# A change to a kernel

A Trainium2 kernel in raw Bass for eight cores. Each change is traced through the code before it is run; then its result is given, and at the end why.

## The inputs

From the reference program:

~~~python
D_MODEL = 1024
BATCH = 1
SEQ = 2048
DEPTH = 1
D_MIX = D_MODEL
D_CONV = D_MIX // 2
CONV_KERNEL = 31
D_GLA_V = D_MIX - D_CONV
D_GLA_K = D_GLA_V // 2
GLA_HEADS = 4
HEAD_K = D_GLA_K // GLA_HEADS
HEAD_V = D_GLA_V // GLA_HEADS
GATE_RANK = 16
GATE_TAU = 16.0
CHUNK = 64
D_FF = ((8 * D_MODEL + 3 * 256 - 1) // (3 * 256)) * 256
D_IN = 2 * D_CONV + 2 * D_GLA_K + 2 * D_GLA_V + GATE_RANK
EPS = 1e-6
kernel_name = "hybrid_conv_gla_adaln_block"
_drawn_inputs = setup_inputs
def setup_inputs(seed: int = 0) -> dict:
    key = jax.random.key(seed)
    ks = jax.random.split(key, 20)
    f32 = jnp.float32
    def nrm(k, shape, scale):
        return jax.random.normal(k, shape, f32) * scale
    return {
        "x": nrm(ks[0], (BATCH, SEQ, D_MODEL), 1.0),
        "c": nrm(ks[1], (BATCH, D_MODEL), 1.0),
        "w_ada": nrm(ks[2], (DEPTH, D_MODEL, 6 * D_MODEL), D_MODEL ** -0.5),
        "b_ada": nrm(ks[3], (DEPTH, 6 * D_MODEL), 0.02),
        "g_mix": 1.0 + nrm(ks[4], (DEPTH, D_MODEL), 0.02),
        "w_in": nrm(ks[5], (DEPTH, D_MODEL, D_IN), D_MODEL ** -0.5),
        "conv_w": nrm(ks[6], (DEPTH, CONV_KERNEL, D_CONV), CONV_KERNEL ** -0.5),
        "conv_b": nrm(ks[7], (DEPTH, D_CONV), 0.02),
        "ln_g": 1.0 + nrm(ks[8], (DEPTH, D_CONV), 0.02),
        "ln_b": nrm(ks[9], (DEPTH, D_CONV), 0.02),
        "w_a2": nrm(ks[10], (DEPTH, GATE_RANK, D_GLA_K), GATE_RANK ** -0.5),
        "b_a2": nrm(ks[11], (DEPTH, D_GLA_K), 0.02),
        "gla_norm_g": 1.0 + nrm(ks[12], (DEPTH, HEAD_V), 0.02),
        "w_out": nrm(ks[13], (DEPTH, D_MIX, D_MODEL), D_MIX ** -0.5),
        "g_ffn": 1.0 + nrm(ks[14], (DEPTH, D_MODEL), 0.02),
        "w_ffn_in": nrm(ks[15], (DEPTH, D_MODEL, 2 * D_FF), D_MODEL ** -0.5),
        "w_ffn_out": nrm(ks[16], (DEPTH, D_FF, D_MODEL), D_FF ** -0.5),
        "w_ada_final": nrm(ks[17], (D_MODEL, 2 * D_MODEL), D_MODEL ** -0.5),
        "b_ada_final": nrm(ks[18], (2 * D_MODEL,), 0.02),
        "g_final": 1.0 + nrm(ks[19], (D_MODEL,), 0.02),
    }
def setup_inputs(seed=0):
    import zlib
    import numpy as np
    out = dict(_drawn_inputs(seed))
    spreads = {}
    factors = {'g_mix': 4.868,
     'conv_b': 48.919,
     'ln_g': 64.0,
     'ln_b': 64.0,
     'b_a2': 8.0,
     'gla_norm_g': 8.0,
     'g_ffn': 15.584,
     'g_final': 9.499,
     'b_ada_final': 3.147}
    for name, (base, spread) in spreads.items():
        noise = np.random.default_rng([zlib.crc32(name.encode()), seed]).standard_normal(out[name].shape)
        drawn = base * np.exp(spread * noise) if base else spread * noise
        out[name] = __import__('jax').numpy.asarray(drawn.astype(out[name].dtype))
    for name, factor in factors.items():
        out[name] = (out[name] * factor).astype(out[name].dtype)
    return out
~~~

## The kernel

This version passes the check below. Parts that the changes do not touch are left out, as marked.

~~~python
from contextlib import ExitStack
import numpy as np
import concourse.bass as bass
from concourse import mybir
ALU = mybir.AluOpType
ACT = mybir.ActivationFunctionType
F32 = mybir.dt.float32
F32R = mybir.dt.float32r
U8 = mybir.dt.uint8
CORES = 8
P = 128
EPS = 1e-6
GATE_TAU = 16.0
C = 128
LEVELS = [64, 32, 16, 8, 4, 2, 1]
T, D = 2048, 1024
OWN = T // CORES
NCH = OWN // C
TAPS, DC = 31, 512
HALO = TAPS - 1
TH = HALO + OWN
KD = D // P
CT = DC // P
RANK, DK = 16, 256
KT = DK // P
HV, DV = 512, 128
HEADS = HV // DV
# ... lines 28 to 30 left out
PT = (T - OWN) // P
KA = RANK + DK
A = KT * NCH
W = 1024
# ... lines 35 to 39 left out
L = range(len(LEVELS))
# ... lines 41 to 44 left out
FIRST = (["a", "k0", "k1", "q0", "q1"] + [f"{s}{j}" for j in range(CT) for s in ("cg", "cv")]
         + [f"v{i}" for i in range(4)])
EARLIER = [n for i in range(PT + 1) for n in [f"xt{i}"] * (i < PT) + [f"xn{i - 1}"] * (i > 0)]
GATES = [f"og{j}" for j in range(CT)]
WOUT = [f"wo{k}" for k in range(KD)]
FFN = [f"{s}{f}" for f in range(FT) for s in ("ga", "up", "dn")]
STREAM = FIRST + EARLIER + GATES + WOUT + FFN
# ... lines 52 to 64 left out
BESIDE_TILE = {2: [("sc2", 6)], 3: [("sc2", 7)]} | {i: [("gt1", i - 4)] for i in range(4, 4 + KD - GT1_LATE)}
BESIDE_OUT = [("gt1", k) for k in range(KD - GT1_LATE, KD)]
BESIDE_FFN = {m * 6 + j: [(LATE[3 + m], 2 * j), (LATE[3 + m], 2 * j + 1)] for m in range(3) for j in range(KD // 2)}
FREED = ([(n + AHEAD + RAW, s) for n in sorted(BESIDE_OWN) for s in BESIDE_OWN[n]]
         + [(PLACE[f"xn{i}"] + RAW, s) for i in sorted(BESIDE_TILE) for s in BESIDE_TILE[i]]
# ... lines 70 to 79 stand in the diff
    NCOL += _n
class Line:
    def __init__(self, sem, names):
        self.sem, self.names, self.next = sem, list(names), 0
        self.at = {n: i + 1 for i, n in enumerate(self.names)}
    def done(self, instruction, name):
        assert self.names[self.next] == name, (self.names[self.next], name)
        self.next = (self.next + 1) % len(self.names)
        instruction.then_inc(self.sem, 1)
    def wait(self, engine, name, unit=0):
        value = unit * len(self.names) + self.at[name]
        if value > 0:
            engine.wait_ge(self.sem, value)
def build_program():
    nc = bass.Bass("TRN2", target_bir_lowering=False)
    def dram(name, shape, dtype=F32, kind="ExternalInput"):
        return nc.dram_tensor(name, shape, dtype, kind=kind).ap()
# ... lines 97 to 106 left out
    d_ada = dram("ada", [8, KD, P, D])
    d_rows = dram("rows", [5, P, D])
    d_win = dram("win", [len(FIRST) + len(GATES), P, W])
    d_xt = dram("xt", [PT, P, W])
    d_xn = dram("xn", [PT, P, W])
# ... lines 112 to 117 stand in the diff
        if name in FIRST:
            return d_win[FIRST.index(name)]
        return {"og": lambda: d_win[len(FIRST) + i], "xt": lambda: d_xt[i], "xn": lambda: d_xn[i],
                "wo": lambda: d_wout[i], "ga": lambda: d_wfi[i], "up": lambda: d_wfi[FT + i],
                "dn": lambda: d_wfo[i]}[s]()
    with ExitStack() as ctx:
        def sem(name):
            return ctx.enter_context(nc.semaphore(name))
# ... lines 126 to 128 left out
        class Region:
            end = 0
            def __init__(self, size):
                self.base = self.next = Region.end
                Region.end += (size + 63) // 64 * 64
                self.limit = Region.end
            def restart(self, at=0):
                self.next = self.base + at
                return self
            def put(self, name, shape, dtype=F32):
                size = int(np.prod(shape)) * (1 if dtype == U8 else 4)
                t = nc.alloc_sbuf_tensor_at(name, [P, *shape], dtype, offset=base + self.next)
                self.next += (size + 31) // 32 * 32
                assert self.next <= self.limit, (name, self.next, self.limit)
                return t
# ... lines 144 to 161 left out
        lo = Region(SPLIT * W * 4).put("lo", [SPLIT, W], F32R)
        r_wka = Region(KD * KA * 4)
# ... lines 164 to 174 left out
        r_xo = Region(KD * TH * 4)
        xo = r_xo.put("xo_sb", [KD, TH])
        sig = r_xo.restart().put("sig", [2, TH])
        cb = r_xo.put("cb", [KA])
        e_at = r_xo.put("e_at", [C])
        e_la = r_xo.put("e_la", [2, DK])
        e_tmp = r_xo.put("e_tmp", [DK])
        e_ksum = r_xo.put("e_ksum", [DK])
        crs = r_xo.put("crs", [OWN])
        h2t = r_xo.restart().put("h2t", [4, OWN])
# ... lines 185 to 191 stand in the diff
        sq = r_wka.restart().put("sq", [D])
        diag = r_wka.put("diag", [NCH, P])
        r_ht = Region(2 * KD * TH * 4)
        h_hi = r_ht.put("h_hi", [KD, TH], F32R)
        h_lo = r_ht.put("h_lo", [KD, TH], F32R)
# ... lines 197 to 201 left out
        r_lq = Region(28 * 1024)
        lev = r_lq.put("lev", [len(LEVELS), A * C])
        ql = r_lq.put("ql", [len(LEVELS), A, 2, C // 2])
# ... lines 205 to 210 stand in the diff
        gt1 = r_lq.put("gt1", [D])
        e_sqo = r_lq.restart(KD * HV * 4).put("e_sqo", [D])
        rows = r_lq.restart().put("rows_sb", [4, D])
        r_qd = Region(4096)
        qd = r_qd.put("qd", [A, 2, C])
# ... lines 216 to 226 left out
        st = r_sv.put("st", [NCH, HEADS, C])
# ... lines 228 to 230 left out
        sil = r_sv.restart().put("sil", [2, OWN])
        af = r_sv.put("af", [2, OWN])
        act_hi = r_sv.put("act_hi", [2, OWN], F32R)
        act_lo = r_sv.put("act_lo", [2, OWN], F32R)
        r_kn = Region(2048)
# ... lines 236 to 254 stand in the diff
        m_bank = [bank[4 + k // 2][:, k % 2 * DK:(k % 2 + 1) * DK] for k in range(KD)]
        out_bank = [[bank[4 + 2 * n + h] for h in range(2)] for n in range(NCH)]
        def vec(name, j=0):
            return vecs[:, COL[name] + j:COL[name] + j + 1]
# ... lines 259 to 269 left out
        loaded = [sem(f"loaded{s}") for s in range(RAW)]
        ada0_in = [sem(f"ada0_in{s}") for s in range(SLOTS0)]
# ... lines 272 to 282 stand in the diff
        gain_v = Line(sem("gain_v"), ["sc1", "gain1"] + [f"sh1-{b}" for b in range(KD // 2)] + ["sh_bc", "cb", "sh2", "sc2", "gain2"])
        xn_a = Line(sem("xn_a"), [f"sq{q}" for q in range(4)] + ["ln", "rstd"])
# ... lines 285 to 289 left out
        wk_v = Line(sem("wk_v"), [f"lo{k}" for k in range(KD)])
        cb_p = Line(sem("cb_p"), ["cb"])
        PROJ = [n for n in FIRST if n[0] != "v"] + [f"vn{n}" for n in range(NCH)]
        BY_V = [f"cv{j}" for j in range(CT)]
# ... lines 294 to 300 stand in the diff
        gl_v = Line(sem("gl_v"), ["min", "la"] + [f"cum{a}" for a in range(A)]
                    + [f"{s}{l}" for l in L for s in ("subq", "subk")] + ["kd"]
                    + [f"{s}{l}" for l in L for s in ("qa", "qb", "k")] + [f"pick{l}" for l in L]
                    + ["pickd0", "pickd1"])
        qd_p = Line(sem("qd_p"), ["qd"])
        ep_t, ep_z, ep_r = (sem(f"ep_{n}") for n in ("turned", "gate", "sums"))
# ... lines 307 to 309 left out
        ev_g = Line(sem("ev_g"), ["min", "la"])
        es_p = sem("es_ksum")
# ... lines 312 to 319 stand in the diff
                     + [n for m in LATE[3:] for n in [f"{m}-lo"] + [f"{m}-{h}" for h in range(2)]] + ["gf"])
        row_a = Line(sem("row_a"), LATE[3:])
        ln_p = Line(sem("ln_p"), ["mean", "v"])
        ln_v = Line(sem("ln_v"), ["c01", "c23", "sum"] + [f"d{j}" for j in range(CT)] + ["q01", "q23", "squares"]
                    + [f"{s}{j}" for s in ("n", "lo") for j in range(CT)])
        ln_a = Line(sem("ln_a"), [f"q{j}" for j in range(CT)] + ["ln", "rstd"]
# ... lines 326 to 364 left out
        def _(sp):
            def stream(name):
                n = PLACE[name]
                if n >= RAW:
                    split(sp, STREAM[n - RAW])
                sp.dma_start(raw[:, n % RAW], source(name)).then_inc(loaded[n % RAW], 16)
            def matrices(s):
                m, k = SUMS[s]
                if s >= 2:
# ... lines 374 to 379 stand in the diff
                for k in range(KD):
                    n = m * KD + k
                    if n >= SLOTS0:
                        before = f"{M01[(n - SLOTS0) // KD]}{(n - SLOTS0) % KD}"
                        m0_v.wait(sp, before)
                    sp.dma_start(ada0[:, n % SLOTS0], d_ada[m, k]).then_inc(ada0_in[n % SLOTS0], 16)
            for n in range(2):
                stream(STREAM[n])
            for to, of in ((eye[:], d_eye), (later[:], d_later[0]), (upto[:], d_later[1]), (valid[:], d_valid),
                           (a2[0:RANK + 1, :], d_a2)):
                sp.dma_start(to, of).then_inc(const_in, 16)
            stream(STREAM[2])
            xn_p.wait(sp, "ss3")
            sp.dma_start(mask_in[:], d_masks).then_inc(masks_in, 16)
            for n in range(3, RAW):
                stream(STREAM[n])
            sp.dma_start(wka[:], d_wka).then_inc(wka_in, 16)
            for s in range(2):
                matrices(s)
# ... lines 399 to 406 stand in the diff
                while following < len(SUMS) and FREED[following - 2][0] <= n:
# ... lines 408 to 410 left out
            for name, n, columns in (("0", 0, slice(0, D)), ("10", 1, half(0)), ("11", 1, half(1))):
                out_v.wait(sp, name)
                sp.dma_start(d_out[chunk(n), columns], e_out[:, n, columns]).then_inc(out_done, 16)
# ... lines 414 to 419 stand in the diff
            m0_p.wait(pool, f"sh1-{KD // 2 - 1}")
            zero_p.done(pool.memset(ql[:], 0.0), "ql")
            set_v.wait(pool, "ksum")
            for i in range(PT + LAG):
                if 1 <= i <= PT:
                    j = i - 1
                    pool.wait_ge(e_gh, i)
                    if j == 0:
                        gl_v.wait(pool, f"pick{L[-1]}")
                    if j >= 2:
                        pool.wait_ge(ep_r, j)
                    pool.tensor_tensor(la_lo[:, j % 2], e_la[:, j % 2], la_hi[:, j % 2].bitcast(F32), ALU.subtract).then_inc(ep_gl, 1)
                if i == 1:
                    gl_p.wait(pool, "diag1")
# ... lines 434 to 436 left out
                if 2 <= i:
# ... lines 438 to 441 left out
                    pool.tensor_tensor(e_ksum[:], e_ksum[:], e_dec[:, j % 2], ALU.add).then_inc(es_p, 1)
# ... lines 443 to 450 left out
        def _(act):
# ... lines 452 to 457 left out
            def earlier_rstd(i, part):
                n = PLACE[f"xn{i}"]
                if part == 0:
# ... lines 461 to 463 left out
                    elif i == 2:
                        gl_p.wait(act, f"lev{L[-1]}")
# ... lines 466 to 472 left out
            def own_first_part(k):
                gain_v.wait(act, f"sh1-{k // 2}")
# ... lines 475 to 500 left out
            def fold(k0, k1):
                for k in range(k0, k1):
                    gain_v.wait(act, "gain1")
                    act.wait_ge(wka_in, 16)
                    wk_a.done(act.activation(wk_hi[:, k], wka[:, k], ACT.Copy, scale=mods["gain1"][:, k:k + 1]), f"hi{k}")
            def own_gate():
                gl_p.wait(act, "z")
# ... lines 508 to 512 left out
            def own_queries():
                proj_a.wait(act, "q1")
                zero_p.wait(act, "qd")
# ... lines 516 to 518 left out
            def own_decays():
# ... lines 520 to 522 left out
                for a in range(A):
                    c = slice(a * C, (a + 1) * C)
                    gl_a.done(act.activation(g_kd[:, c], g_cum[:, c], ACT.Exp, scale=-1.0,
                                             bias=g_cum[:, (a + 1) * C - 1:(a + 1) * C]), f"kdec{a}")
            def own_levels(part):
                ls = slice(0, 4) if part == 0 else slice(4, len(LEVELS))
                gl_v.wait(act, f"subk{3 if part == 0 else L[-1]}")
                gl_a.done(act.activation(lev[:, ls], lev[:, ls], ACT.Exp), f"lexp{part}")
            def own_kn():
                gl_p.wait(act, "kn")
                gl_a.done(act.activation(kn[:].rearrange("p a t -> p (a t)"), bank[5][:], ACT.Copy), "kn")
            def evacuate(name):
# ... lines 535 to 548 left out
                elif name[:2] == "cg":
                    j = int(name[2])
                    if j >= 2:
                        proj_v.wait(act, f"cv{j - 2}")
                    h_v.wait(act, f"lo{KD - 1}")
                    ins = act.activation(sig[:, j % 2], b[:, 0:TH], ACT.Sigmoid)
                else:
                    ins = act.activation(vn[:, int(name[2])], b[:], ACT.Copy)
# ... lines 557 to 568 stand in the diff
                act.wait_ge(ep_z, i + 1)
# ... lines 570 to 576 left out
            def conv_norm(step):
                if step == 0:
                    for j in range(CT):
                        ln_v.wait(act, f"d{j}")
                        ln_a.done(act.activation(csq[j], conv[:, j], ACT.Square), f"q{j}")
                elif step == 1:
                    ln_p.wait(act, "v")
                    ln_a.done(act.activation(crs[:], bank[3][:, OWN:2 * OWN], ACT.Ln, scale=1.0 / DC, bias=eps[:]), "ln")
                    ln_a.wait(act, "ln")
                    ln_a.done(act.activation(crs[:], crs[:], ACT.Exp, scale=-0.5), "rstd")
                else:
                    for j in range(CT):
                        ln_v.wait(act, f"n{j}")
                        ln_a.done(act.activation(conv[:, j], conv[:, j], ACT.Silu, scale=vec("ln_g", j), bias=vec("ln_b", j)),
                                  f"y{j}")
                    for j in range(CT):
                        ln_a.wait(act, f"y{j}")
                        gl_p.wait(act, f"lev{L[-1]}")
                        ln_a.done(act.activation(yc_hi[:, j], conv[:, j], ACT.Copy), f"hi{j}")
            for part in range(2):
# ... lines 597 to 602 stand in the diff
                if 1 <= i <= PT:
# ... lines 604 to 606 left out
                if 1 <= i <= PT:
                    ev_g.wait(act, "la", j)
                    if j >= 2:
                        act.wait_ge(ep_r, j)
# ... lines 611 to 616 left out
                if i < PT:
# ... lines 618 to 621 left out
                    act.activation(e_at[0:RANK, :], bank[i % 2][0:RANK, KA:KA + C], ACT.Copy).then_inc(e_aT, 1)
                if 1 <= i <= PT:
                    act.wait_ge(ep_r, i)
# ... lines 625 to 635 left out
            def row_rstd(line, of, n, m):
# ... lines 637 to 645 left out
                line.done(act.activation(n_rstd[:, m:m + 1], n_ssq[:, 2 * m + 1:2 * m + 2], ACT.Ln, scale=1.0 / D,
                                         bias=n_rstd[:, m:m + 1]), f"ln{n}")
                line.wait(act, f"ln{n}")
                line.done(act.activation(n_rstd[:, m:m + 1], n_rstd[:, m:m + 1], ACT.Exp, scale=-0.5), f"rstd{n}")
            def own_gate_out(j):
                through(act, f"og{j}")
# ... lines 652 to 671 stand in the diff
            for i in range(4):
# ... lines 673 to 699 left out
            for f in range(FT):
# ... lines 701 to 709 left out
                if f in ROW_STEPS[::2]:
# ... lines 711 to 716 left out
                    else:
                        sum_p.wait(act, f"{LATE[LATE.index(m) - 1]}-1")
# ... lines 719 to 726 left out
        def _(dve):
# ... lines 728 to 749 left out
            for k in range(KD - 1):
                mod_step(1, k, every, f"sh1{k}", f"sh1{k - 1}" if k else None)
                if k == 3:
# ... lines 753 to 755 left out
                    gain_v.wait(dve, "sc1")
                    gain_v.done(dve.scalar_tensor_tensor(mods["gain1"][:], mods["m_sc1"][:], 1.0,
                                                         vecs[:, COL["g_mix"]:COL["g_mix"] + KD], ALU.add, ALU.mult), "gain1")
                    gain_v.wait(dve, "gain1")
                    xn_a.wait(dve, "rstd")
                    for j in range(KD):
                        xr_v.done(dve.scalar_tensor_tensor(xo[:, j], xo[:, j], mods["gain1"][:, j:j + 1], xrs[:],
                                                           ALU.mult, ALU.mult), f"xr{j}")
# ... lines 764 to 772 left out
            for k in range(KD):
                h_a.wait(dve, f"hi{k}")
                gain_v.wait(dve, f"sh1-{k // 2}")
# ... lines 776 to 792 left out
                    wk_v.done(dve.scalar_tensor_tensor(wk_lo[:, k], wka[:, k], mods["gain1"][:, k:k + 1],
                                                       wk_hi[:, k].bitcast(F32), ALU.mult, ALU.subtract), f"lo{k}")
            def shift_products():
                cb_p.wait(dve, "cb")
                h_v.wait(dve, f"lo{KD - 1}")
                gain_v.done(dve.tensor_copy(cb[:], bank[7][:, 0:KA]), "cb")
# ... lines 799 to 808 left out
            def own_subtract(l0, l1):
                if l0 == 0:
                    gl_v.wait(dve, f"cum{A - 1}")
                    cb_p.wait(dve, "cb")
# ... lines 813 to 818 left out
            def own_kd():
                gl_a.wait(dve, f"kdec{A - 1}")
                proj_a.wait(dve, "q1")
                gl_v.done(dve.tensor_tensor(g_kd[:], g_kd[:], g_k[:], ALU.mult), "kd")
            def own_levels(l0, l1):
                zero_p.wait(dve, "ql")
# ... lines 825 to 836 left out
            def own_picks(l0, l1):
                if l0 == 0:
                    zero_p.wait(dve, "st")
                for l in range(l0, l1):
                    s = LEVELS[l]
                    gl_p.wait(dve, f"lev{l}")
# ... lines 843 to 847 left out
            def own_diagonal():
                gl_v.wait(dve, f"pick{L[-1]}")
                for n in range(NCH):
                    gl_p.wait(dve, f"diag{n}")
                    gl_v.done(dve.copy_predicated(st[:, n].rearrange("p h t -> p (h t)"), masks[:, len(LEVELS) * NM:
                                                  (len(LEVELS) + 1) * NM], bank[5 + n][:]), f"pickd{n}")
            def conv_input(name):
# ... lines 855 to 857 left out
                proj_a.wait(dve, f"cg{j}")
# ... lines 859 to 899 left out
            set_v.done(dve.memset(e_at[0:RANK + 1, :], 1.0), "eaT")
# ... lines 901 to 909 stand in the diff
                            ln_v.wait(dve, "c23")
                        ln_v.done(dve.tensor_tensor(to, *of, ALU.add), name)
                elif step == 0:
                    ln_p.wait(dve, "mean")
# ... lines 914 to 925 stand in the diff
                        ln_v.done(dve.tensor_tensor(conv[:, j], conv[:, j], crs[:], ALU.mult), f"n{j}")
                else:
                    for j in range(CT):
                        ln_a.wait(dve, f"hi{j}")
                        ln_v.done(dve.tensor_tensor(yc_lo[:, j], conv[:, j], yc_hi[:, j].bitcast(F32), ALU.subtract), f"lo{j}")
            def row_sum(to, name, h, b):
# ... lines 932 to 948 stand in the diff
                gain_v.wait(dve, "sc2")
                gain_v.done(dve.scalar_tensor_tensor(mods["gain2"][:], mods["m_sc2"][:], 1.0,
                                                     vecs[:, COL["g_ffn"]:COL["g_ffn"] + KD], ALU.add, ALU.mult), "gain2")
            def earlier_gate(i):
                gate = e_la[:, i % 2]
                if i >= 2:
# ... lines 955 to 974 stand in the diff
                    e_sq.wait(dve, "rstd", i)
# ... lines 976 to 979 left out
                    if i == 0:
                        gain_v.wait(dve, "cb")
                    dve.scalar_tensor_tensor(e_ka[:, i % 2], bank[i % 2][:, 0:KA], e_rstd[:, i:i + 1], cb[:],
                                             ALU.mult, ALU.add).then_inc(ev_ka, 1)
# ... lines 984 to 990 left out
                    second_part(f"og{i - PT + 1}")
# ... lines 992 to 999 stand in the diff
                    dve.scalar_tensor_tensor(e_dec[:, j % 2], e_ka[:, j % 2, RANK:KA], valid[:, j:j + 1], e_dec[:, j % 2],
                                             ALU.mult, ALU.mult).then_inc(ev_k, 1)
                if i < PT - 1:
# ... lines 1003 to 1010 stand in the diff
                    if j >= 2:
# ... lines 1012 to 1037 stand in the diff
                vector_step(m, k)
            for n in range(NCH):
                second_part(f"wo{5 + n}")
                s_a.wait(dve, f"rstd{n}")
                s_v.done(dve.tensor_scalar(rs[:, n], rs[:, n], vec("gla_g"), HEAD_K ** -0.5, ALU.mult, ALU.mult), f"g{n}")
                og_a.wait(dve, f"og{CT - 1}")
# ... lines 1044 to 1068 left out
            gain_v.wait(dve, "gain2")
            gain_v.wait(dve, "sh2")
# ... lines 1071 to 1091 left out
            for f in range(FT):
# ... lines 1093 to 1106 left out
                ff_v.done(dve.tensor_tensor(act_lo[:, f % 2], af[:, f % 2], act_hi[:, f % 2].bitcast(F32), ALU.subtract), "lo")
                for m, k in BESIDE_FFN.get(f, []):
                    vector_step(m, k)
                if f in ROW_STEPS[::2]:
                    m = LATE[3 + ROW_STEPS.index(f) // 2]
                    row_a.wait(dve, m)
                    if m != "gt2":
                        sum_p.wait(dve, f"{LATE[LATE.index(m) - 1]}-1")
# ... lines 1115 to 1140 left out
        def _(pe):
# ... lines 1142 to 1172 left out
            def project(name):
# ... lines 1174 to 1176 left out
                if p >= 4:
                    before = PROJ[p - 4]
                    (proj_v if before in BY_V else proj_a).wait(pe, before)
# ... lines 1180 to 1186 left out
            def own_gate():
                proj_a.wait(pe, "a")
                gain_v.wait(pe, f"sh1-{KD // 2 - 1}")
# ... lines 1190 to 1194 left out
            def shift_products():
                gain_v.wait(pe, "sh_bc")
# ... lines 1197 to 1201 left out
            def own_kn():
                gl_v.wait(pe, "kd")
                gain_v.wait(pe, f"sh1-{KD // 2 - 1}")
                for a in range(A):
                    ins = pe.transpose(bank[5][:, a * C:(a + 1) * C], g_kd[:, a * C:(a + 1) * C], eye[:])
                gl_p.done(ins, "kn")
            def own_level(l):
# ... lines 1209 to 1215 stand in the diff
                    gl_v.wait(pe, "min")
                    gl_a.wait(pe, "abs")
# ... lines 1218 to 1227 left out
            def own_diagonal():
                gl_a.wait(pe, "qb1")
                for n in range(NCH):
                    gl_v.wait(pe, f"pick{3 + n}")
                    for f in range(KT):
                        ins = pe.matmul(bank[5 + n][:, f * 2 * C:(f + 1) * 2 * C], fn(g_k[:], f, n),
                                        qd[:, f * NCH + n].rearrange("p e t -> p (e t)"), start=True, stop=True)
                    gl_p.done(ins, f"diag{n}")
            def second_shift():
# ... lines 1237 to 1242 stand in the diff
                    s, i = made(name), int(name[1])
                    for m in range(NCH):
                        p = len(PROJ) - NCH + m
                        if i == 0:
                            before = PROJ[p - 4]
                            (proj_v if before in BY_V else proj_a).wait(pe, before)
                        t = slice(HALO + m * C, HALO + (m + 1) * C)
                        ins = three(bank[p % 4][:], [(h_hi[:, 2 * i + k, t], h_lo[:, 2 * i + k, t], hi[:, s, half(k)], lo[:, s, half(k)])
                                                     for k in range(2)], start=i == 0, stop=i == 3)
                    free(ins, name)
                else:
# ... lines 1254 to 1259 stand in the diff
                if i == 0:
                    wk_v.wait(pe, f"lo{KD - 1}")
                if i >= 2:
                    ev_g.wait(pe, "min", i - 2)
                else:
                    for name in PROJ[-4:]:
                        if PROJ.index(name) % 4 == i % 4:
                            (proj_v if name in BY_V else proj_a).wait(pe, name)
# ... lines 1268 to 1270 left out
            def earlier_decays(i):
# ... lines 1272 to 1274 left out
                else:
                    set_a.wait(pe, "upto")
                    for name in PROJ[-4:]:
                        if PROJ.index(name) % 4 == 2:
                            (proj_v if name in BY_V else proj_a).wait(pe, name)
# ... lines 1280 to 1283 left out
                ins.then_inc(ep_r, 1)
            def earlier_turn(i):
                pe.wait_ge(ev_ka, i + 1)
                pe.transpose(bank[i % 2][:, KA:KA + P], e_ka[:, i % 2, 0:P], eye[:]).then_inc(ep_t, 1)
# ... lines 1288 to 1304 left out
            def row_sum(name, h, b):
# ... lines 1306 to 1311 left out
                else:
                    row_v.wait(pe, f"{name}-lo")
                    if name != "gt2":
                        row_v.wait(pe, f"{LATE[LATE.index(name) - 1]}-1")
# ... lines 1316 to 1319 left out
            def conv_norm(step):
                if step == 0:
                    ln_v.wait(pe, "sum")
                    gain_v.wait(pe, "gain2")
                    ln_p.done(pe.matmul(bank[3][:, 0:OWN], ones[:], crs[:], start=True, stop=True), "mean")
                else:
                    ln_v.wait(pe, "squares")
                    ln_p.done(pe.matmul(bank[3][:, OWN:2 * OWN], ones[:], csq[0], start=True, stop=True), "v")
# ... lines 1328 to 1344 left out
            for i in range(1, PT + LAG):
# ... lines 1346 to 1358 left out
                    earlier_decays(i - 1)
                if i >= LAG:
# ... lines 1361 to 1371 stand in the diff
                return h // 2, slice(h % 2 * HEAD_K, (h % 2 + 1) * HEAD_K)
            for h in range(HEADS):
# ... lines 1374 to 1378 left out
            for h in range(HEADS):
                f, r = head(h)
# ... lines 1381 to 1387 stand in the diff
                if k < CT:
                    ln_v.wait(pe, f"lo{k}")
# ... lines 1390 to 1394 left out
            def attend(n):
                b = bank[0 if n == 0 else 3]
                if n == 0:
                    s_a.wait(pe, "s")
                    qd_p.wait(pe, "qd")
# ... lines 1400 to 1486 left out
    return np.concatenate(held, axis=1).astype(np.float32)
def kernel(x, c, w_ada, b_ada, g_mix, w_in, conv_w, conv_b, ln_g, ln_b, w_a2, b_a2, gla_norm_g, w_out, g_ffn,
# ... lines 1489 to 1491 left out
    def columns(v):
        return np.asarray(v).reshape(-1, P).T
    def tile(w):
        return np.asarray(w).reshape(KD, P, -1).transpose(1, 0, 2)
# ... lines 1496 to 1502 stand in the diff
        if s in ("k", "q", "cg", "cv", "og"):
            at = {"k": K, "q": Q, "cg": CG, "cv": CV, "og": OG}[s] + int(i) * P
# ... lines 1505 to 1511 left out
    shared = {
# ... lines 1513 to 1519 left out
        "ada": np.concatenate([ada[[1, 0, 3, 4, 2, 5]], ada_final[[1, 0]]], axis=0),
        "rows": np.stack([np.broadcast_to(np.asarray(v), (P, D)) for v in
                          (b_ada[part(2)], b_ada[part(5)], bf[part(1)], bf[part(0)], g_final)]),
        "win": np.stack(blocks),
# ... lines 1524 to 1529 stand in the diff
    maps = []
    for core in range(CORES):
        own = x[core * OWN:(core + 1) * OWN]
        earlier = before[core * OWN:core * OWN + PT * P].reshape(PT, P, D)[::-1]
# ... lines 1534 to 1543 left out
~~~

## The check

Each version is built for the chip and then run in the instruction-level simulator with its race detector on. The run must end, and the outputs must be finite and agree with the reference within bounds. A version can fail by a data race, a semaphore race, a deadlock, NaN or inf, wrong values, a read of memory that it has not written, or a refusal by the build. The simulator fills memory that was never written with NaN and refuses most reads of bytes that still belong to an earlier tile.

## Change 1, to the kernel above

~~~diff
--- before.py
+++ after.py
@@ -70,10 +70,18 @@
          + [(PLACE["ga0"], s) for s in BESIDE_OUT]
          + [(PLACE[f"dn{f}"] + 3 + RAW, s) for f in sorted(BESIDE_FFN) for s in BESIDE_FFN[f]])
 SUMS = [s for _, s in FREED]
+GROUPS, PARTS = 8, 4
+SHIFTS = 4
+STEP = P // SHIFTS
+CONV_AFTER = {"v0": 0, "v2": 1}
+CONV_TILE = {1: 2, 2: 3}
+CONV_NORM = {5: -1, 8: 0, 10: 1, 13: 2}
+ROWS_OUT = {14: 0, 16: 1, 18: 2, 20: 3}
+ROWS_BACK = {15: 0, 17: 1, 23: 2, 25: 3}
 WV_AFTER = ["xn3", "xn5", "xn7", "xn9"]
 WV_PART = KD // len(WV_AFTER)
 VECS = [("c", KD), ("sh1", KD), ("sc1", KD), ("sh2", KD), ("sc2", KD), ("g_mix", KD), ("g_ffn", KD), ("conv_b", CT),
-        ("ln_g", CT), ("ln_b", CT), ("gla_g", 1), ("taps", TAPS * CT)]
+        ("ln_g", CT), ("ln_b", CT), ("gla_g", 1)]
 COL, NCOL = {}, 0
 for _name, _n in VECS:
     COL[_name] = NCOL
@@ -112,6 +120,8 @@
     d_wout = dram("wout", [KD, P, W])
     d_wfi = dram("wfi", [2 * FT, P, W])
     d_wfo = dram("wfo", [FT, P, W])
+    d_cw = dram("cw", [CT, P, W])
+    d_u = dram("u_rows", [CT, P, TH + 1], kind="Internal")
     d_out = dram("y", [OWN, D], kind="ExternalOutput")
     def source(name):
         s, i = name.rstrip("0123456789"), int(name.lstrip("abcdefghijklmnopqrstuvwxyz") or 0)
@@ -185,7 +195,9 @@
         p_hi = r_xo.restart().put("p_hi", [D], F32R)
         p_lo = r_xo.put("p_lo", [D], F32R)
         ones_r = r_xo.put("ones_r", [P], F32R)
-        e_ka = r_wka.put("e_ka", [2, KA])
+        u4 = [r_wka.put("u4a", [PARTS, TH - 2])]
+        cw = [r_wka.put("cwa", [PARTS * GROUPS, STEP])]
+        e_ka = r_wka.restart().put("e_ka", [2, KA])
         e_dec = r_wka.put("e_dec", [2, DK])
         e_hi = r_wka.put("e_hi", [2, DK], F32R)
         e_lo = r_wka.put("e_lo", [2, DK], F32R)
@@ -205,6 +217,8 @@
         ada0 = r_lq.restart().put("ada0", [SLOTS0, D])
         acc0 = r_lq.put("acc0", [2, D])
         sh_bc = r_lq.restart().put("sh_bc", [KD, P])
+        u4.append(r_lq.restart(7744).put("u4b", [PARTS, TH - 2]))
+        cw.append(r_lq.put("cwb", [PARTS * GROUPS, STEP]))
         wv = r_lq.restart().put("wv_sb", [KD, HV])
         yc_hi = r_lq.put("yc_hi", [CT, OWN], F32R)
         yc_lo = r_lq.put("yc_lo", [CT, OWN], F32R)
@@ -236,19 +250,19 @@
         kn = r_kn.put("kn", [A, P])
         later = r_kn.restart().put("later_sb", [P])
         upto = r_kn.put("upto_sb", [P])
-        r_u = Region(CT * (TH + OWN) * 4)
-        u = r_u.put("u", [CT, TH])
+        r_u = Region(CT * (TH + 1 + OWN) * 4)
+        u = r_u.put("u", [CT, TH + 1])
         conv = r_u.put("conv", [CT, OWN])
+        csq = r_u.restart().put("csq", [CT, OWN])
         x1 = r_u.restart().put("x1", [NCH, D])
         r_m = Region((len(LEVELS) + 1) * NM)
         masks = r_m.put("masks_sb", [(len(LEVELS) + 1) * NM], U8)
         la_lo = r_m.restart().put("la_lo", [2, DK], F32R)
         sog = r_m.restart().put("sog", [CT, OWN])
-        r_s = Region(2 * OWN * 4 + 4 * HALO * 4)
+        r_s = Region(2 * OWN * 4)
         xrs = r_s.put("xrs", [TH])
         la_hi = r_s.restart().put("la_hi", [2, DK], F32R)
-        csq = r_s.restart().put("csq01", [2, OWN])
-        csq = [csq[:, 0], csq[:, 1]] + [r_xo.restart(j * OWN * 4).put(f"csq{j + 2}", [OWN])[:] for j in range(2)]
+        csq = [csq[:, j] for j in range(CT)]
         g_tmp = nc.alloc_sbuf_tensor_at("g_tmp", [P, A * C], F32, offset=base + r_g.base + 5 * A * C * 4)
         assert Region.end <= room, (Region.end, room)
         bank = [ctx.enter_context(nc.psum_tensor(f"bank{b}", [P, NM], F32)) for b in range(8)]
@@ -272,11 +286,13 @@
         ada_in = [sem(f"ada_in{s}") for s in range(2)]
         row_in = [sem(f"row_in{s}") for s in range(5)]
         xown_in = sem("xown_in")
+        rows_out = sem("rows_out")
+        rows_back = [sem(f"rows_back{s}") for s in range(2)]
         out_done = sem("out_done")
         split_hi, split_lo, used = (sem(n) for n in ("split_hi", "split_lo", "used"))
         set_v = Line(sem("set_v"), ["ones", "eps", "aT"] + [f"mask{l}" for l in range(len(LEVELS) + 1)] + ["eaT", "ksum"])
         set_a = Line(sem("set_a"), ["cact", "later", "upto", "ones"])
-        zero_p = Line(sem("zero_p"), ["qd", "st", "ql"])
+        zero_p = Line(sem("zero_p"), ["u", "qd", "st", "ql"])
         M01 = ["sc1", "sh1"]
         m0_v = Line(sem("m0_v"), [f"{m}{k}" for m in M01 for k in range(KD)][:-1] + [f"sh1{KD - 1}-{h}" for h in range(2)])
         m0_p = Line(sem("m0_p"), ["sc1"] + [f"sh1-{b}" for b in range(KD // 2)])
@@ -294,7 +310,8 @@
         proj_a = Line(sem("proj_a"), [n for n in PROJ if n not in BY_V])
         proj_v = Line(sem("proj_v"), [s + str(j) for j in range(CT) for s in ("uh", "cv")])
         og_a = Line(sem("og_a"), GATES)
-        conv_v = Line(sem("conv_v"), [f"{j}t{k}" for k in range(TAPS) for j in range(CT)])
+        conv_p = Line(sem("conv_p"), [f"c{j}" for j in range(CT)])
+        conv_a = Line(sem("conv_a"), [f"c{j}" for j in range(CT)])
         gl_p = Line(sem("gl_p"), ["z", "kn"] + [f"lev{l}" for l in L] + ["diag0", "diag1"])
         gl_a = Line(sem("gl_a"), ["abs", "exp", "ln", "qb0", "qb1", "ecum"] + [f"kdec{a}" for a in range(A)]
                     + ["lexp0", "lexp1", "kn"])
@@ -312,8 +329,6 @@
         ev_ka = sem("ev_ka")
         ev_k = sem("ev_k")
         ev_lo, ep_gl = sem("ev_kdlo"), sem("ep_gatelo")
-        CONV_STEPS = [1, 2, 5, 3]
-        CONV_TILES = [i for i in range(4, PT + 1) if i not in BESIDE_TILE]
         ada_v = Line(sem("ada_v"), [f"{m}{k}" for m, k in SUMS])
         sum_p = Line(sem("sum_p"), ["sh2", "sc2"] + [f"{m}-{h}" for m in LATE[2:] for h in range(2)])
         row_v = Line(sem("row_v"), [f"gt1-{h}" for h in range(2)]
@@ -374,6 +389,24 @@
                     before = SUMS[s - 2]
                     ada_v.wait(sp, f"{before[0]}{before[1]}")
                 sp.dma_start(ada[:, s % 2], d_ada[2 + LATE.index(m), k]).then_inc(ada_in[s % 2], 16)
+            def rows_away(j):
+                proj_v.wait(sp, f"cv{j}")
+                zero_p.wait(sp, "u")
+                sp.dma_start(d_u[j], u[:, j]).then_inc(rows_out, 16)
+            def rows_again(j):
+                b = j // 2
+                if j == 0:
+                    wk_v.wait(sp, f"lo{KD - 1}")
+                    cb_p.wait(sp, "cb")
+                elif j == 2:
+                    gl_p.wait(sp, f"lev{L[-1]}")
+                else:
+                    conv_p.wait(sp, f"c{j - 1}")
+                sp.dma_start(cw[b][:].rearrange("p a m -> p (a m)"), d_cw[j]).then_inc(rows_back[b], 16)
+                sp.wait_ge(rows_out, 16 * (j + 1))
+                for s in range(SHIFTS):
+                    sp.dma_start(u4[b][s * STEP:(s + 1) * STEP], d_u[j].rearrange("(q c) t -> c q t", q=PARTS)[:, :, s:s + TH - 2]
+                                 ).then_inc(rows_back[b], 16)
             sp.dma_start(vecs[:], d_vecs).then_inc(vecs_in, 16)
             sp.dma_start(xo[:], d_xo).then_inc(xo_in, 16)
             for m, name in enumerate(M01):
@@ -399,8 +432,14 @@
             following = 2
             for n in range(RAW, len(STREAM)):
                 stream(STREAM[n])
+                if n in ROWS_OUT:
+                    rows_away(ROWS_OUT[n])
+                if n in ROWS_BACK:
+                    rows_again(ROWS_BACK[n])
                 if STREAM[n] in WV_AFTER:
                     gl_p.wait(sp, f"lev{L[-1]}")
+                    if STREAM[n] != WV_AFTER[0]:
+                        conv_p.wait(sp, f"c{CT - 1}")
                     part = WV_AFTER.index(STREAM[n])
                     k = slice(part * WV_PART, (part + 1) * WV_PART)
                     sp.dma_start(wv[:, k], d_wv[:, k]).then_inc(wv_in, 16)
@@ -414,6 +453,7 @@
             sp.wait_ge(out_done, 16 * 3)
         @block.gpsimd
         def _(pool):
+            zero_p.done(pool.memset(u[:, :, TH:TH + 1], 0.0), "u")
             zero_p.done(pool.memset(qd[:], 0.0), "qd")
             xn_p.wait(pool, "ss3")
             zero_p.done(pool.memset(st[:], 0.0), "st")
@@ -557,12 +597,18 @@
                 proj_a.done(ins, name)
             beside = {2: lambda: fold(0, 4), 3: lambda: (own_gate(), fold(4, KD)), 5: lambda: (own_queries(), own_decays()),
                       8: lambda: own_levels(0), 10: lambda: own_levels(1), 12: own_kn}
+            def conv_out(j):
+                b = bank[6 if j < 2 else 3]
+                conv_p.wait(act, f"c{j}")
+                conv_a.done(act.activation(conv[:, j], b[:, j % 2 * OWN:(j % 2 + 1) * OWN], ACT.Identity, bias=vec("conv_b", j)), f"c{j}")
             for n, name in enumerate(FIRST):
                 if STREAM[n + AHEAD] in FIRST + ["xt0"]:
                     first_part(STREAM[n + AHEAD])
                 evacuate(name)
                 if n in beside:
                     beside[n]()
+                if n and FIRST[n - 1] in CONV_AFTER:
+                    conv_out(CONV_AFTER[FIRST[n - 1]])
             for n in range(NCH):
                 evacuate(f"vn{n}")
             def earlier_gate(i):
@@ -597,6 +643,10 @@
                 earlier_rstd(0, part)
             for i in range(PT + LAG):
                 j = i - 1
+                if i - 1 in CONV_TILE:
+                    conv_out(CONV_TILE[i - 1])
+                if i in (9, 12):
+                    conv_norm((9, 12).index(i))
                 if i == 2:
                     gl_p.wait(act, f"lev{L[-1]}")
                     act.dma_start(gt1[:], d_rows[0]).then_inc(row_in[0], 16)
@@ -652,20 +702,18 @@
                 og_a.done(act.activation(sog[:, j], bank[j % 2][:, 0:OWN], ACT.Silu), f"og{j}")
             gl_v.wait(act, "pickd1")
             own_gate_out(0)
+            conv_norm(2)
             own_gate_out(1)
             s_p.wait(act, "ksum")
             through(act, f"xt{PT - 1}")
             for k in range(KD):
                 s_a.done(act.activation(mt[:, k], bank[2][:, 0:DK], ACT.Copy, scale=mods["m_sh1"][:, k:k + 1]), f"t{k}")
             first_part("wo0")
-            conv_norm(0)
             first_part("wo1")
             own_gate_out(2)
             first_part("wo2")
             s_p.wait(act, "kv")
             s_a.done(act.activation(state0[:], bank[2][:, 0:KT * DV].rearrange("p (f v) -> p f v", f=KT), ACT.Copy), "s")
-            conv_norm(1)
-            conv_norm(2)
             first_part("wo3")
             ln_v.wait(act, f"lo{CT - 1}")
             act.dma_start(x1[:], d_xown.rearrange("n p d -> p n d")).then_inc(xown_in, 16)
@@ -901,9 +949,7 @@
             set_v.done(dve.memset(e_ksum[:], 0.0), "ksum")
             def conv_norm(step):
                 if step == -1:
-                    dve.wait_ge(ep_r, PT)
-                    for j in range(CT):
-                        conv_v.wait(dve, f"{j}t{TAPS - 1}")
+                    conv_a.wait(dve, f"c{CT - 1}")
                     for to, of, name in ((csq[0], (conv[:, 0], conv[:, 1]), "c01"), (csq[1], (conv[:, 2], conv[:, 3]), "c23"),
                                          (crs[:], (csq[0], csq[1]), "sum")):
                         if name == "sum":
@@ -914,12 +960,13 @@
                     for j in range(CT):
                         ln_v.done(dve.scalar_tensor_tensor(conv[:, j], bank[3][:, 0:OWN], -1.0 / DC, conv[:, j],
                                                            ALU.mult, ALU.add), f"d{j}")
+                elif step == 1:
                     for to, of, name in ((csq[0], csq[1], "q01"), (csq[2], csq[3], "q23"), (csq[0], csq[2], "squares")):
                         ln_a.wait(dve, f"q{CT - 1}")
                         if name == "squares":
                             ln_v.wait(dve, "q23")
                         ln_v.done(dve.tensor_tensor(to, to, of, ALU.add), name)
-                elif step == 1:
+                elif step == 2:
                     ln_a.wait(dve, "rstd")
                     for j in range(CT):
                         ln_v.wait(dve, f"d{j}")
@@ -932,17 +979,6 @@
                 dve.wait_ge(row_in[{"gt1": 0, "gt2": 1, "scf": 2, "shf": 3}[name]], 16)
                 sum_p.wait(dve, f"{name}-{h}")
                 row_v.done(dve.tensor_tensor(to[:, half(h)], b[:], to[:, half(h)], ALU.add), f"{name}-{h}")
-            def convolve(first, count):
-                for n in range(first, min(first + count, TAPS * CT)):
-                    k, j = divmod(n, CT)
-                    tap = vec("taps", k * CT + j)
-                    if k == 0:
-                        proj_v.wait(dve, f"cv{j}")
-                        ins = dve.tensor_scalar(conv[:, j], u[:, j, 0:OWN], tap, vec("conv_b", j), ALU.mult, ALU.add)
-                    else:
-                        conv_v.wait(dve, f"{j}t{k - 1}")
-                        ins = dve.scalar_tensor_tensor(conv[:, j], u[:, j, k:k + OWN], tap, conv[:, j], ALU.mult, ALU.add)
-                    conv_v.done(ins, f"{j}t{k}")
             def second_gain():
                 sum_p.wait(dve, "sc2")
                 gain_v.done(dve.tensor_tensor(mods["m_sc2"][:], bank[3][:, 0:KD], vecs[:, COL["sc2"]:COL["sc2"] + KD], ALU.add), "sc2")
@@ -955,20 +991,13 @@
                     dve.wait_ge(ep_gl, i - 1)
                 e_g.wait(dve, "abs", i)
                 ev_g.done(dve.tensor_scalar(gate, bank[i % 2][:, 0:DK], 0.0, 1.0 / GATE_TAU, ALU.min, ALU.mult), "min")
-                some_convolution(0)
                 e_g.wait(dve, "ln", i)
                 ev_g.wait(dve, "min", i)
                 ev_g.done(dve.scalar_tensor_tensor(gate, e_tmp[:], -1.0 / GATE_TAU, gate, ALU.mult, ALU.add), "la")
-            def some_convolution(place):
-                convolve(some_convolution.done, CONV_STEPS[place])
-                some_convolution.done += CONV_STEPS[place]
-            some_convolution.done = 0
             for i in range(PT + LAG):
                 j = i - 1
                 if 2 <= i <= PT:
                     earlier_gate(j)
-                if i > 1:
-                    some_convolution(1)
                 if i + 1 < PT:
                     second_part(f"xt{i + 1}")
                 if i < PT:
@@ -992,8 +1021,6 @@
                 elif i == PT + 1:
                     second_part("og2")
                     second_part("og3")
-                else:
-                    some_convolution(2)
                 if 1 <= i <= PT:
                     dve.wait_ge(e_e, j + 1)
                     dve.wait_ge(ev_ka, j + 1)
@@ -1003,8 +1030,6 @@
                     second_part(f"xn{i}")
                 for m, k in BESIDE_TILE.get(i, []):
                     vector_step(m, k)
-                if i in CONV_TILES:
-                    some_convolution(3)
                 if 1 <= i <= PT:
                     dve.wait_ge(e_h, j + 1)
                     dve.wait_ge(ev_k, j + 1)
@@ -1012,26 +1037,24 @@
                         through(dve, f"xn{j - 2}")
                     dve.scalar_tensor_tensor(e_lo[:, j % 2], e_dec[:, j % 2], e_rstd[:, j:j + 1], e_hi[:, j % 2].bitcast(F32),
                                              ALU.mult, ALU.subtract).then_inc(ev_lo, 1)
-                if i == PT - 2:
+                if i == 6:
                     second_gain()
-            convolve(some_convolution.done, TAPS * CT)
-            conv_norm(-1)
+                if i in CONV_NORM:
+                    conv_norm(CONV_NORM[i])
             through(dve, f"xn{PT - 1}")
             for k in range(KD):
                 s_a.wait(dve, f"t{k}")
                 s_v.done(dve.scalar_tensor_tensor(mt[:, k], m_bank[k], mods["gain1"][:, k:k + 1], mt[:, k], ALU.mult, ALU.add), f"mt{k}")
-            conv_norm(0)
             second_part("wo0")
             second_part("wo1")
+            conv_norm(3)
             s_p.wait(dve, "kv")
             s_a.wait(dve, "s")
             for f in range(KT):
                 ins = dve.scalar_tensor_tensor(state1[:, f], state0[:, f], g_ecum[:, (f * NCH + 1) * C - 1:(f * NCH + 1) * C],
                                                bank[2][:, (KT + f) * DV:(KT + f + 1) * DV], ALU.mult, ALU.add)
             s_v.done(ins, "s1")
-            conv_norm(1)
             second_part("wo2")
-            conv_norm(2)
             second_part("wo3")
             second_part("wo4")
             for m, k in BESIDE_OUT:
@@ -1209,7 +1232,7 @@
                 gl_v.wait(pe, f"k{l}")
                 b = bank[4 + (l + 2) % 4]
                 if l == 0:
-                    gain_v.wait(pe, "gain1")
+                    conv_a.wait(pe, "c1")
                 if l == 1:
                     gain_v.wait(pe, "sh2")
                 if l == 2:
@@ -1237,6 +1260,21 @@
                 ada_v.wait(pe, f"sh2{KD - 1}")
                 gain_v.wait(pe, "cb")
                 column_sum(bank[7], pacc, sum_p, "sh2")
+            def convolve(j):
+                b, buf = bank[6 if j < 2 else 3], j // 2
+                pe.wait_ge(rows_back[buf], 16 * (SHIFTS + 1) * (j % 2 + 1))
+                if j == 0:
+                    gain_v.wait(pe, "gain1")
+                elif j == 2:
+                    proj_a.wait(pe, f"cg{CT - 1}")
+                else:
+                    conv_a.wait(pe, f"c{j - 1}")
+                for g in range(GROUPS):
+                    for q in range(PARTS):
+                        ins = pe.matmul(b[q * STEP:(q + 1) * STEP, j % 2 * OWN:(j % 2 + 1) * OWN], cw[buf][:, q * GROUPS + g],
+                                        u4[buf][:, q, SHIFTS * g:SHIFTS * g + OWN], start=g == 0, stop=g == GROUPS - 1,
+                                        skip_group_check=True)
+                conv_p.done(ins, f"c{j}")
             beside = {2: own_gate, 3: shift_products, 10: second_shift, 12: own_kn}
             for n, name in enumerate(FIRST):
                 if name[0] == "v":
@@ -1254,6 +1292,8 @@
                     free(project(name), name)
                 if n in beside:
                     beside[n]()
+                if name in CONV_AFTER:
+                    convolve(CONV_AFTER[name])
             def earlier_project(i):
                 s = made(f"xt{i}")
                 b = bank[i % 2]
@@ -1361,11 +1401,15 @@
                     free(earlier_update(i - LAG, 1), f"xn{i - LAG}")
                 if i < PT:
                     earlier_gate(i)
+                if i in CONV_TILE:
+                    convolve(CONV_TILE[i])
                 if i == 4:
                     ada_v.wait(pe, f"sc2{KD - 1}")
+                    conv_a.wait(pe, f"c{CT - 1}")
                     column_sum(bank[3], pacc, sum_p, "sc2")
+                if i in (7, 11):
+                    conv_norm((7, 11).index(i))
             gate(2)
-            conv_norm(0)
             s_v.wait(pe, f"mt{KD - 1}")
             pe.wait_ge(wv_in, 16 * len(WV_AFTER))
             def head(h):
@@ -1381,7 +1425,6 @@
                 ins = pe.matmul(bank[2][r, (KT + f) * DV:(KT + f + 1) * DV], kn[:, f * NCH, r], vn[:, 0, h * DV:(h + 1) * DV],
                                 start=True, stop=True)
             s_p.done(ins, "kv")
-            conv_norm(1)
             gate(3)
             def project_out(k, n, h):
                 s = made(f"wo{k}")
@@ -1496,7 +1539,12 @@
     def part(m):
         return slice(m * D, (m + 1) * D)
     vecs = np.concatenate([columns(v) for v in (c, b_ada[part(0)], b_ada[part(1)], b_ada[part(3)], b_ada[part(4)], g_mix, g_ffn,
-                                                conv_b, ln_g, ln_b, gla_norm_g, conv_w[0])], axis=1)
+                                                conv_b, ln_g, ln_b, gla_norm_g)], axis=1)
+    cw = np.zeros((CT, SHIFTS, STEP, PARTS, GROUPS, STEP), np.float32)
+    taps = np.asarray(conv_w[0]).reshape(TAPS, CT, PARTS, STEP)
+    for k in range(TAPS):
+        for m in range(STEP):
+            cw[:, k % SHIFTS, m, :, k // SHIFTS, m] = taps[k, :, :, m]
     heads = {"a": np.concatenate([w_in[:, AL:AL + RANK], w_in[:, CV:CV + P - RANK]], axis=1)}
     for name in FIRST + GATES:
         s, i = name[:-1], name[-1]
@@ -1524,6 +1572,7 @@
         "wout": np.asarray(w_out[0]).reshape(KD, P, W),
         "wfi": wfi.reshape(KD, P, 2 * FT, P).transpose(2, 1, 0, 3).reshape(2 * FT, P, W),
         "wfo": np.asarray(w_ffn_out[0]).reshape(FT, P, W),
+        "cw": cw.reshape(CT, P, W),
     }
     shared = {n: np.ascontiguousarray(a) for n, a in shared.items()}
     before = np.concatenate([np.zeros((T - OWN, D), x.dtype), x], axis=0)
~~~

### Trace

1. The hunks, in order.
 - Constants: new maps; `taps` leaves `VECS`.
 - DRAM: `d_cw`, `d_u` [4,128,287].
 - `r_wka`: `u4a`, `cwa`, then `e_ka` after a restart.
 - `r_lq`: `u4b` at 7744, then `cwb`.
 - `r_u`: rows of TH+1, and `csq` laid over `u`; `r_s` shrinks.
 - Semaphores: `rows_out` (one), `rows_back` (two), `conv_p`, `conv_a`; `zero_p` gains "u"; `conv_v` goes.
 - SP: `rows_away`, `rows_again`, and a `c3` wait before later `wv` parts.
 - Pool: memset of `u[:, :, TH:TH + 1]`.
 - ACT: `conv_out`; `conv_norm` steps move.
 - DVE: tap loop removed; norm steps go to tiles 5, 8, 10, 13; `second_gain` to tile 6.
 - PE: `convolve` into banks 6 and 3; moved norm matmuls; new waits.
 - Host: `cw` array.

2. Do the shapes and the convolution agree? TH = 286. Shift s copies `s:s + TH - 2`, 284 columns; s = 3 ends at 287 = TH+1. The matmul reads `SHIFTS * g:SHIFTS * g + OWN`; g = 7 gives 28..284. Column 286 comes from the memset, and its tap k = 31 has weight zero, so no NaN enters. In `cw`, partition is (k%4)*32+m, block is q*8+k//4, column m; the u4 row is s*32+c for channel q*32+c. Tap k = 4g+s meets u[t+k]. The reshape is 4*32 = 128 by 4*8*32 = 1024. The values are right.

3. Space. `u4a` takes 4*284*4 = 4544 and `cwa` 4096, 8640 of the 8704 in `r_wka`, if the cursor there stands at the base; the lines setting it are left out. `u` is 4592, padded to 4608; `conv` adds 4096, reaching 8704. The region asks 4*543*4 = 8688, rounded to 8704: an exact fit. `csq` ends at 4096 and stays below `conv`. `xrs` (1144) and `la_hi` (2048) fit in 2048. `u4b` runs 7744 to 12288 and `cwb` to 16384, where `wv` also ends.

4. Is overwritten memory free? `u4a`/`cwa` replace `wka`: `rows_again(0)` waits `wk_v` "lo7", which follows ACT's read through `hi7`, and `cb_p` "cb". `e_ka` then replaces `u4a`: its first write takes the output of `earlier_project(0)`, issued on PE after `convolve(0)` and `convolve(1)`, and the Trainium skill's TensorE page says matmuls complete in program order. `u4b` waits "lev6". The first `wv` part covers bytes 0 to 4096, clear of 7744; the next parts wait `c3`.

5. `csq` lies on `u`, which DMAs read. DVE's step -1 waits `conv_a` "c3", which needs `conv_p` "c3", then `rows_back[1]` at 160, then `rows_again(3)`, which waited `rows_out` at 64: all four `rows_away` transfers. That total is the full count, so this overlay closes.

6. PSUM. `convolve(0)` waits "gain1" for bank 6, and `own_level(0)` now waits `conv_a` "c1". Bank 3 last held cg3 (PROJ index 11, 11 % 4 = 3), and `convolve(2)` waits that. j = 1 uses columns 256:512; its start clears bits, not data, while `conv_a` "c0" has already read. The four q write different quadrants, so their starts do not disturb each other. `column_sum` for "sc2" waits `c3`; "mean" waits "gain2", after DVE read bank 3.

7. Could the moved norm steps hang? DVE 5 makes "sum"; PE 7 makes "mean" after gain2 of DVE 6; DVE 8 makes d; ACT 9 squares; DVE 10 sums; PE 11 makes "v"; ACT 12 makes rstd; DVE 13 uses it. Each step waits on an earlier tile's work. The removed `ep_r` wait guarded `csq` halves inside `r_xo`; `csq` no longer lies there, and `crs` has its own bytes there.

8. SP against PE: FIRST has 17 names, so n = 14 is v1, 17 is xt0, 23 is xn2, 25 is xn3. `rows_away(0..3)` at 14, 16, 18, 20 wait cv0..cv3 (indices 6, 8, 10, 12), whose loads were issued earlier. `rows_again(2)` at 23 waits "lev6" and must precede `convolve(2)` in tile 1. The calls of `own_level` and the value of RAW are left out, so no cycle can be shown there.

9. `rows_back`: does a partial count satisfy PE? For j = 0 the wait is 16*5*1 = 80, and `rows_again(1)` issues nothing until `conv_p` "c0". So only five transfers are outstanding at 80, and ten at 160. Every wait is for a full total. Sound for both buffers.

10. `rows_out`: the same question. Each `rows_away` adds 16 to one semaphore, and `rows_again` has `sp.wait_ge(rows_out, 16 * (j + 1))`.
 - n = 14: transfer 0 issued. n = 15: wait 16; only transfer 0 is outstanding. Full.
 - n = 16: transfer 1. n = 17: wait 32; two issued. Full.
 - n = 18: transfer 2. n = 20: transfer 3, gated only by `proj_v` "cv3" and `zero_p` "u".
 - n = 23: `rows_again(2)` waits 48, while 64 can arrive.
 Unless SP already knows that transfer 2 has landed, the further 16 above 32 may mix increments of transfers 2 and 3. Nothing printed waits for 48 between n = 18 and n = 20; `stream` waits on raw splitting and `rows_again(2)`'s other wait is `gl_p` "lev6".

11. Does sharing the SP queue order them? The Trainium skill's DMA page says completion is not FIFO per issuing engine, and that two DMAs in flight on one semaphore can fill a wait before the earlier has fully landed: one semaphore per in-flight transfer. Here some engines may finish transfer 3 while another still owes transfer 2. If the wait for 48 came while that holds, it could pass, and the four shifted reads of `d_u[2]` might take rows not yet written. "lev6" is a matmul event and not itself a wait on `rows_out`. The wait of 64 at n = 25 is a full total but comes after those reads.

12. Weighing. Layout, arithmetic, PSUM reuse and norm order close on the printed lines. What stays open is the third `rows_out` wait, which different increments can meet unless SP already knows that transfer 2 has landed. An unordered read of `d_u[2]` would be its consequence, so the semaphore fault should be named first. A detector treating one queue's completions as ordered would let it through, which leaves some chance. The forecast is a semaphore race at the wait for 48.

Verdict before the run: it fails with a semaphore race (chance of passing: 27 in 100).

### Result

The version passed the check. It also gave the right result on a Trainium2 chip.

## Why change 1 passed

A near version deadlocked:

~~~text
DeadlockException: Deadlock detected!
simulate(): machine quiescent with 5 timeline(s) still parked — deadlock:
  Core 0: PE waits for SP, SP waits for PE.
  Core 0: PE is stuck at I-3799 (EventSemaphore, just before kernel.py:1273): rows_back1 (Sem126) is 80 and must be >= 160. SP I-303 (DMACopy, kernel.py:405) would add 16, but comes 7 instructions after I-296, where SP is stuck; 4 more instructions would add to it.
  Core 0: SP is stuck at I-296 (EventSemaphore, just before kernel.py:444): conv_p (Sem148) is 3 and must be >= 4. PE I-3832 (Matmult, kernel.py:1273) would add 1, but comes 33 instructions after I-3799, where PE is stuck.
[cut]
~~~

From that version to this one:

~~~diff
--- before.py
+++ after.py
@@ -78,5 +78,5 @@
 CONV_NORM = {5: -1, 8: 0, 10: 1, 13: 2}
 ROWS_OUT = {14: 0, 16: 1, 18: 2, 20: 3}
-ROWS_BACK = {15: 0, 17: 1, 23: 2, 27: 3}
+ROWS_BACK = {15: 0, 17: 1, 23: 2, 25: 3}
 WV_AFTER = ["xn3", "xn5", "xn7", "xn9"]
 WV_PART = KD // len(WV_AFTER)
@@ -439,5 +439,6 @@
                 if STREAM[n] in WV_AFTER:
                     gl_p.wait(sp, f"lev{L[-1]}")
-                    conv_p.wait(sp, f"c{CT - 1}")
+                    if STREAM[n] != WV_AFTER[0]:
+                        conv_p.wait(sp, f"c{CT - 1}")
                     part = WV_AFTER.index(STREAM[n])
                     k = slice(part * WV_PART, (part + 1) * WV_PART)
~~~

The near version broke where SP and PE feed each other around the fourth convolution. PE in `convolve(3)` waits for `rows_back[1]` at 16 * 5 * 2 = 160. Only `rows_again(3)` brings the second 80, and SP issues it. SP also waits for `conv_p` "c3" before later `wv` parts, because `u4b` starts at byte 7744 and the second part covers 4096 to 8192.

The near version had `27: 3`, and waited for "c3" already after `xn3`, which is n = 25. SP parked at `conv_p` 3 of 4, with the five copies of `rows_again(3)` behind it; PE parked at `rows_back1` 80 of 160. The message names both sides.

Here `25: 3` stands, and in the loop body `rows_again` runs before the `WV_AFTER` block of the same trip. Moreover `if STREAM[n] != WV_AFTER[0]:` drops the "c3" wait for the first part, whose bytes 0 to 4096 lie clear of `u4b`. The wait first comes at `xn5`, n = 29, with all ten copies issued. `rows_again(3)` itself needs "c2", from PE's tile 1, and `rows_out` at 64, from the four `rows_away` copies that SP has issued by n = 20. Either edit alone is not run. The rule, that a wait must not stand ahead of what feeds it on the same queue, comes from the code and the message.

The trace in hindsight. Step 12 went wrong. It turned `sp.wait_ge(rows_out, 16 * (j + 1))` at j = 2 into the forecast without following what the waits that SP passes before it show of transfer 2. Step 12 itself left some chance.

The count in step 10 is right: 48 is awaited when 64 can arrive; but that alone does not show a mix. The DMA page does warn of two transfers in flight on one semaphore. The passing version still has the wait for 48, and the simulator reported nothing. One right result on a chip shows that run only, not that the mix cannot happen.

Step 8 stopped too early at "no cycle can be shown there". The printed loop showed more: `rows_again(ROWS_BACK[n])` stands above the `WV_AFTER` block, `xn3` is n = 25, and the first part is exempt from "c3". Following `rows_again(3)`, `convolve(3)` and that wait would have ruled out the near version's cycle. Step 4 had the bytes that make the exemption safe.

Step 7 named the wrong bytes for the removed `ep_r` wait. The old step -1 wrote `csq[0]` and `csq[1]`, which the removed line `csq = r_s.restart().put("csq01", [2, OWN])` laid in `r_s` over `la_hi`; the halves in `r_xo` were `csq[2]` and `csq[3]`, which step -1 did not write. Its conclusion stands, because `csq` has left `r_s` as well.

To carry over. When a copy and a buffer-reuse wait are both placed by stream index on one queue, list them in program order and check that every copy the awaited work needs is issued before the wait. Report a partial-total semaphore wait as a risk on the DMA page's word only after checking that no wait passed before it shows the counted transfers landed.
